# Two-stage conditioned transformer: differential attention, Fourier mixing and mixer layers

A Trainium2 kernel in raw Bass, and a series of changes to it. Each change is traced through the code, then its result is given.

The program is written once into five queues: SP issues the DMAs, and each compute engine has a `Lane` whose items wait on tokens (a semaphore and a count) of earlier items. Weight blocks stream through the four slots of `RAW`; a block is either split by ACT and DVE into a high part in `WH` and a low part in `WL`, or consumed by `gemv`, which reduces it against `CB` into the modulation columns `MOD`. PE forms each weight product as three float32r matmuls into a ring of six PSUM banks, while `PG` and `PN` keep two more banks for attention values and for statistics. `Slots`, `Ring` and the `stream` tables record the release tokens of the buffers they hand out, and the next owner names them in its waits. The first stage runs feed-forward blocks, differential attention and Fourier mixing on `X` and `Y` held in SBUF, and `second` finishes with the mixer layers.

## The inputs

The reference program's inputs, by name, type and shape:

~~~text
x: float32 [1, 512, 1024]
c: float32 [1, 1024]
ctx: float32 [1, 256, 1024]
c_ctx: float32 [1024]
norm_g: float32 [2, 3, 1024]
w_mod: float32 [2, 1024, 9216]
b_mod: float32 [2, 9216]
ffn1_w_gu: float32 [2, 1024, 5632]
ffn1_w_d: float32 [2, 2816, 1024]
ffn2_w_gu: float32 [2, 1024, 5632]
ffn2_w_d: float32 [2, 2816, 1024]
attn_w_qkv: float32 [1, 1024, 3072]
attn_w_o: float32 [1, 1024, 1024]
attn_q_g: float32 [1, 64]
attn_k_g: float32 [1, 64]
attn_lam_q1: float32 [1, 64]
attn_lam_k1: float32 [1, 64]
attn_lam_q2: float32 [1, 64]
attn_lam_k2: float32 [1, 64]
attn_sub_g: float32 [1, 128]
fourier_w: float32 [1, 1024, 1024]
ln_in_g_2: float32 [1024]
ln_in_b_2: float32 [1024]
w_in_2: float32 [2, 1024, 1888]
conv_a_w_2: float32 [2, 31, 256]
conv_a_b_2: float32 [2, 256]
ln_a_g_2: float32 [2, 256]
ln_a_b_2: float32 [2, 256]
qk_norm_q_2: float32 [2, 64]
qk_norm_k_2: float32 [2, 64]
sgu_ln_g_2: float32 [2, 256]
sgu_ln_b_2: float32 [2, 256]
sgu_w_2: float32 [2, 4, 128, 128]
sgu_b_2: float32 [2, 4, 128]
mla_q_norm_2: float32 [2, 192]
mla_w_uq_2: float32 [2, 192, 384]
mla_kv_norm_2: float32 [2, 128]
mla_w_ukv_2: float32 [2, 128, 512]
w_out_2: float32 [2, 1024, 1024]
ln_mix_g_2: float32 [2, 1024]
ln_mix_b_2: float32 [2, 1024]
ffn_w_up_2: float32 [2, 1024, 5632]
ffn_conv_w_2: float32 [2, 3, 5632]
ffn_conv_b_2: float32 [2, 5632]
ffn_w_down_2: float32 [2, 2816, 1024]
ln_ffn_g_2: float32 [2, 1024]
ln_ffn_b_2: float32 [2, 1024]
~~~

## The kernel

This version passes the check below. Parts that the changes do not touch are left out, as marked.

~~~python
import math
from contextlib import ExitStack
import numpy as np
import concourse.bass as bass
from concourse import mybir
F = mybir.dt.float32
R = mybir.dt.float32r
ALU = mybir.AluOpType
ACT = mybir.ActivationFunctionType
AXX = mybir.AxisListType.X
NX, NY, NT = 512, 256, 768
FT = 22
NRAW, NHL = 4, 4
UPB = 8
ALPHA = 4 ** 0.25
VEC1 = [("ng", 96), ("bm", 288), ("qg", 1), ("kg", 1), ("sg", 1), ("lam", 256)]
VEC2 = [("lig", 8), ("lib", 8)] + [(n + str(l), k) for l in range(2) for n, k in (
    ("caw", 62), ("cab", 2), ("lag", 2), ("lab", 2), ("gq", 1), ("gk", 1), ("mq", 2), ("mkv", 1),
    ("lmg", 8), ("lmb", 8), ("fcw", 132), ("fcb", 44), ("lfg", 8), ("lfb", 8))]
def offsets(spec):
    out, n = {}, 0
    for name, k in spec:
        out[name] = (n, k)
        n += k
    return out, n
V1, NV1 = offsets(VEC1)
V2, NV2 = offsets(VEC2)
class Lane:
    def __init__(self, sem):
        self.sem, self.n, self.items, self.seen = sem, 0, [], {}
    def put(self, make, *need, sig=True):
        waits = {}
        for sem, val in need:
            if self.seen.get(sem.name, 0) < val:
                self.seen[sem.name] = val
                waits[sem.name] = (sem, val)
        self.items.append((list(waits.values()), make, sig))
        if sig:
            self.n += 1
            return (self.sem, self.n)
    def run(self, eng):
        for waits, make, sig in self.items:
            for sem, val in waits:
                eng.wait_ge(sem, val)
            ins = make(eng)
            if sig:
                ins.then_inc(self.sem, 1)
class Slots:
    def __init__(self, aps):
        self.aps, self.rel, self.pos = aps, [()] * len(aps), 0
    def take(self):
        i = self.pos % len(self.aps)
        self.pos += 1
        rel, self.rel[i] = self.rel[i], None
        assert rel is not None
        return i, self.aps[i], rel
    def give(self, i, *toks):
        self.rel[i] = toks
class Bank:
    def __init__(self, ring, i, n, ap, rel):
        self.ring, self.i, self.n, self.ap, self.rel, self.tok = ring, i, n, ap, rel, None
    def __getitem__(self, k):
        return self.ap[k]
    def free(self, *toks):
        for j in range(self.i, self.i + self.n):
            self.ring.rel[j] = toks
class Ring:
    def __init__(self, ps, n):
        self.ps, self.nb, self.pos, self.rel = ps, n, 0, [()] * n
    def take(self, n=1):
        self.pos += -self.pos % n
        i = self.pos % self.nb
        self.pos += n
        assert None not in self.rel[i:i + n]
        rel = tuple(t for j in range(i, i + n) for t in self.rel[j])
        self.rel[i:i + n] = [None] * n
        return Bank(self, i, n, self.ps[:, i * 512:(i + n) * 512], rel)
def program(nc, wst, vec1, vec2, cst, rope, rope96, xT, yT, sg, cb, out, nblk, raws=None, stop=99):
    ctx = ExitStack()
    base = (nc.sbuf_base + 63) // 64 * 64
    def at(name, off, n, dt=F):
        return nc.alloc_sbuf_tensor_at(name, [128, n], dt, offset=base + off)
    OX, OY, OHH, OHL, OAH, OAL = 0, 16384, 24576, 49152, 73728, 98304
    ORAW, OWH, OWL, OG, OPT, OM = 122880, 139264, 155648, 172032, 184320, 196608
    Xt = at("X", OX, 4096)
    Yt = at("Y", OY, 2048)
    HH = at("HH", OHH, 6144, R)
    HL = at("HL", OHL, 6144, R)
    AH = at("AH", OAH, 6144, R)
    AL = at("AL", OAL, 6144, R)
    RAW = at("RAW", ORAW, NRAW * 1024)
    WH = at("WH", OWH, NHL * 1024, R)
    WL = at("WL", OWL, NHL * 1024, R)
    Gt = at("G", OG, 3072)
    PTH = at("PTH", OPT, 1536, R)
    PTL = at("PTL", OPT + 6144, 1536, R)
    mpos = [OM]
    def misc(name, n, dt=F):
        o = mpos[0]
        mpos[0] = (o + 4 * n + 31) // 32 * 32
        assert base + mpos[0] <= nc.sbuf_usable_end, (name, mpos)
        return at(name, o, n, dt)
    CST = misc("CST", 643)
    ROPE = misc("ROPE", 1024)
    VA = misc("VA", NV1)
    MOD = misc("MOD", 288)
    ACC = misc("ACC", 768)
    SM = misc("SM", 8 * 32)
    MH = misc("MH", 16)
    ST = misc("ST", 8 * 8)
    LM = misc("LM", 8)
    SGV = misc("SGV", 1)
    A2t = at("A2t", OPT + 8192, 512)
    OF = at("OF", OAH, 4096)
    QKV = [[at(f"QKV{s}{i}", OAH + 16384 + s * 16384 + i * 8192, 2048, R) for i in range(2)] for s in range(2)]
    VB = at("VB", OY, NV2)
    R96 = at("R96", OY + 4096, 1024)
    HT1 = at("HT1", OHH + 16384, 2048)
    HT2 = at("HT2", OHL + 16384, 2048)
    AT1 = at("AT1", OAH + 16384, 2048)
    AT2 = at("AT2", OAL + 16384, 2048)
    HM = at("HM", OHH, 4096)
    CQH = at("CQH", OHL, 1024, R)
    CQL = at("CQL", OHL + 4096, 1024, R)
    CKH = at("CKH", OHL + 8192, 512, R)
    CKL = at("CKL", OHL + 10240, 512, R)
    PTF = at("PTF", OPT, 3072)
    ps_t = ctx.enter_context(nc.psum_tensor("PS", [128, 4096], F))
    PS = ps_t[:, :]
    def sem(name):
        return ctx.enter_context(nc.semaphore(name))
    pe, act, dve, pool = (Lane(sem(n)) for n in ("s_pe", "s_act", "s_dve", "s_pool"))
    sp = Lane(None)
    s_raw = [sem(f"s_raw{i}") for i in range(NRAW)]
    s_c, s_xy, s_v2, s_sg, s_out, s_cb, s_rope = (sem(n) for n in ("s_c", "s_xy", "s_v2", "s_sg", "s_out", "s_cb", "s_rope"))
    ring = Ring(PS, 6)
    PG, PN = PS[:, 3072:3584], PS[:, 3584:4096]
    st = {"pg": (), "pn": (), "acc": None, "accuse": (), "huse": (), "ause": ()}
    ones, bd, ident = CST[:, 640:641], CST[:, 641:643], CST[:, 0:128]
    permA, permB = CST[:, 128:256], CST[:, 256:384]
    COS, SIN = ROPE[:, 0:512], ROPE[:, 512:1024]
    C96, S96 = R96[:, 0:512], R96[:, 512:1024]
    def X(m):
        return Xt[:, m * 512:(m + 1) * 512]
    def Y(m):
        return Yt[:, m * 256:(m + 1) * 256]
    def v1(name, i=0, n=1):
        return VA[:, V1[name][0] + i:V1[name][0] + i + n]
    def v2(name, i=0, n=1):
        return VB[:, V2[name][0] + i:V2[name][0] + i + n]
    def f32(ap):
        return ap.bitcast(F)
    ndma = {}
    def load(sem_, dst, src, *need):
        sp.put(lambda e: e.dma_start(dst, src).then_inc(sem_, 16), *need, sig=False)
        ndma[sem_.name] = ndma.get(sem_.name, 0) + 16
        return (sem_, ndma[sem_.name])
    def act_fn(o, i, fn, *need, bias=None, scale=None, accum=None):
        kw = {}
        if bias is not None:
            kw["bias"] = bias
        if scale is not None:
            kw["scale"] = scale
        if accum is not None:
            kw["accum_out"] = accum
        return act.put(lambda e: e.activation(o, i, fn, **kw), *need)
    def tt(o, a, b, op, *need, lane=None):
        return (lane or dve).put(lambda e: e.tensor_tensor(o, a, b, op), *need)
    def ts(o, a, s1, s2, op0, op1, *need, lane=None):
        if s2 is None:
            return (lane or dve).put(lambda e: e.tensor_scalar(o, a, s1, None, op0), *need)
        return (lane or dve).put(lambda e: e.tensor_scalar(o, a, s1, s2, op0, op1), *need)
    def stt(o, a, s, b, op0, op1, *need):
        return dve.put(lambda e: e.scalar_tensor_tensor(out=o, in0=a, scalar=s, in1=b, op0=op0, op1=op1), *need)
    def mm(o, l, r, start, stop, *need, sig=False):
        return pe.put(lambda e: e.matmul(o, l, r, start=start, stop=stop), *need, sig=sig)
    def split(src, hi, lo, need, lane=None):
        t = act_fn(hi, src, ACT.Copy, *need)
        return tt(lo, src, f32(hi), ALU.subtract, t, *need, lane=lane)
    descs = []
    stream = {"split": 0, "rel": {}, "lo": {}, "dma": 0, "ahead": False}
    hlb, cnt = [], 0
    for raw_ in raws or ():
        hlb.append(cnt)
        cnt += not raw_
    def advance(b):
        while raws and stream["split"] < nblk:
            s = stream["split"]
            if s > b and (not stream["ahead"] or hlb[s] >= NHL and hlb[s] - NHL not in stream["rel"]):
                break
            while stream["dma"] < min(s + NRAW, nblk):
                d = stream["dma"]
                if d == NRAW:
                    load_first()
                need = stream["lo"][d - NRAW] if d >= NRAW else ()
                load(s_raw[d % NRAW], RAW[:, (d % NRAW) * 1024:(d % NRAW + 1) * 1024], wst[d], *need)
                stream["dma"] += 1
            raw = RAW[:, (s % NRAW) * 1024:(s % NRAW + 1) * 1024]
            here = (s_raw[s % NRAW], 16 * (s // NRAW + 1))
            if raws[s]:
                stream["lo"][s] = gemv(*raws[s], raw, here)
            else:
                h = hlb[s] % NHL
                hi, lo = WH[:, h * 1024:(h + 1) * 1024], WL[:, h * 1024:(h + 1) * 1024]
                need = [here, stream["rel"][hlb[s] - NHL]] if hlb[s] >= NHL else [here]
                stream["lo"][s] = (split(raw, hi, lo, need),)
            stream["split"] += 1
    class Unit:
        def __init__(self, desc, n=1):
            j = len(descs)
            assert j % UPB + n <= UPB
            descs.extend(desc)
            b = self.b = j // UPB
            advance(b)
            self.h = hlb[b] if raws else 0
            o = (self.h % NHL) * 1024 + (j % UPB) * 128
            self.hi, self.lo = WH[:, o:o + 128 * n], WL[:, o:o + 128 * n]
            self.tok = stream["lo"].get(b, ((s_c, 0),))[0]
            self.last = (j + n) % UPB == 0
        def used(self, tok):
            if self.last:
                stream["rel"][self.h] = tok
    def align():
        while len(descs) % UPB:
            descs.append(())
    def W(name, l, r0, c0, nr=128, ncol=128, dc=0):
        return [((name, l, r0, c0, nr, ncol, dc),)]
    def mm3(o, u, x, start, stop, need, K=128, sig=False):
        hi, lo = x
        mm(o, u.hi[0:K], hi, start, False, *need)
        mm(o, u.hi[0:K], lo, False, False)
        return mm(o, u.lo[0:K], hi, False, stop, sig=sig)
    def lin(units, xs, N, bk=None, outap=None, need=()):
        bk = bk or ring.take(2 if N > 512 else 1)
        chunks = [(c, min(c + 512, N)) for c in range(0, N, 512)]
        K = len(xs)
        for k in range(K):
# ... lines 238 to 240 left out
            for c, d in chunks:
                last = (c, d) == chunks[-1] and (k == K - 1 or u.last)
                t = mm3(bk[:, c:d], u, (hi[0:rows, c:d], lo[0:rows, c:d]), k == 0, k == K - 1, nd, rows, sig=last)
                nd = []
            if t:
# ... lines 246 to 248 left out
    def lin_many(tiles, xs, N):
        bks = [ring.take(2 if N > 512 else 1) for _ in tiles]
        chunks = [(c, min(c + 512, N)) for c in range(0, N, 512)]
        K = len(xs)
        for k in range(K):
            hi, lo, ready, rows = xs[k]
            for units, bk in zip(tiles, bks):
                u = Unit(units[k])
                nd = [u.tok, ready] + (list(bk.rel) if k == 0 else [])
                for c, d in chunks:
                    last = d == N and (k == K - 1 or u.last)
                    t = mm3(bk[:, c:d], u, (hi[0:rows, c:d], lo[0:rows, c:d]), k == 0, k == K - 1, nd, rows, sig=last)
                    nd = []
# ... lines 262 to 265 left out
    def lin_tok(u_list, xs, ntile, width, bk):
        t = None
        for i in range(ntile):
            for k, u in enumerate(u_list):
# ... lines 270 to 274 left out
                mm(o, hi[:, s], u.lo, False, False)
                t = mm(o, lo[:, s], u.hi, False, k == len(u_list) - 1, sig=(i == ntile - 1))
        for u in u_list:
            u.used(t)
        bk.tok = t
    small = Slots([SM[:, i * 32:(i + 1) * 32] for i in range(8)])
    class Stat:
        def __init__(self, srcs, ntok, ng, inv, eps):
            nt = ntok // 128
            for t in range(nt):
                for i, (ap, K, sel, toks) in enumerate(srcs):
                    tk = mm(PN[:, t * ng:(t + 1) * ng], ap[0:K, t * 128:(t + 1) * 128], sel[0:K, :],
                            i == 0, i == len(srcs) - 1, *toks, *st["pn"], sig=(t == nt - 1 and i == len(srcs) - 1))
            self.read = tk
            self.i, sm, rel = small.take()
            n = nt * ng
            self.nt, self.ng = nt, ng
            if eps is None:
                self.tok = ts(sm[:, 0:n], PN[:, 0:n], inv, None, ALU.mult, None, tk, *rel)
                st["pn"] = (self.tok,)
                self.r = sm[:, 0:n]
            else:
                t1 = ts(sm[:, 0:n], PN[:, 0:n], inv, eps, ALU.mult, ALU.add, tk, *rel)
                st["pn"] = (t1,)
                self.r, self.sm = sm[:, 16:16 + n], sm
                self.tok = tt(self.r, sm[:, 0:n], MH[:, 0:n], ALU.pow, t1, s_mh, *rel, lane=pool)
        def spread(self, buf=None, *need):
            bk = ring.take(2 if self.nt > 4 else 1)
            tok = self.tok
            if self.ng == 2:
                n = self.nt * 2
                wide = self.r.rearrange("p (g o) -> p g o", o=1).broadcast_to([128, n, 64])
                o = buf[:, 0:n * 64].rearrange("p (g o) -> p g o", o=64)
                tok = dve.put(lambda e: e.tensor_copy(o, wide), tok, *need)
            for t in range(self.nt):
                l = self.r[:, t:t + 1].broadcast_to([128, 128]) if self.ng == 1 else buf[:, t * 128:(t + 1) * 128]
                bk.tok = mm(bk[:, t * 128:(t + 1) * 128], l, ident, True, True, tok, *bk.rel, sig=(t == self.nt - 1))
            small.give(self.i, bk.tok)
            return bk
    c_tok, rope_tok, xy_tok = (s_c, 32), (s_rope, 16), (s_xy, 32)
    def load_first():
        load(s_xy, Xt[:, :], xT)
        load(s_xy, Yt[:, :], yT)
        load(s_c, VA[:, :], vec1)
        load(s_c, CST[:, :], cst)
        load(s_rope, ROPE[:, :], rope)
    s_mh = pool.put(lambda e: e.memset(MH[:, :], -0.5))
    modtok = {}
    todo = [(l, j) for l in range(2) for j in range(72)]
    CB, PROD = PTF[:, 0:2048], PTF[:, 2048:3072]
    gv = {"c": None, "prod": (), }
    z_tok = dve.put(lambda e: e.memset(MOD[:, :], 0.0))
    gv["scr"] = [z_tok] * 3
    SCRt = at("SCR", OHL, 3072)
    SCR = [SCRt[:, i * 1024:(i + 1) * 1024] for i in range(3)]
    def load_c(*need):
        t = load(s_cb, CB, cb, *need)
        gv["c"] = act_fn(CB, CB, ACT.Silu, t)
    def mcol(l, chunk, k, s):
        o = l * 144 + (chunk * 8 + k) * 2 + s
        return MOD[:, o:o + 1]
    def gemv(l, j, raw, here):
        ch, k = j // 8, j % 8
        tok = [here, gv["c"], z_tok]
        rest, dst = (), raw
        if l == 0 and ch < 2:
            dst = SCR[ch]
            tok.append(gv["scr"][ch])
        if l == 0 and ch < 2 and k % 2:
            yo = mcol(l, ch, k, 1)
            gv["scr"][2] = dve.put(lambda e: e.tensor_tensor_reduce(SCR[2], raw, CB[:, 1024:2048], 1.0, 0.0, ALU.mult, ALU.add, yo),
                                   *tok, gv["scr"][2])
            rest = (gv["scr"][2],)
        elif l == 0 and ch < 5:
            t = tt(PROD, raw, CB[:, 1024:2048], ALU.mult, here, gv["c"], *gv["prod"], lane=pool)
            gv["prod"] = (act_fn(PROD, PROD, ACT.Copy, t, z_tok, accum=mcol(l, ch, k, 1)),)
            if ch < 2:
                rest = (t,)
            else:
                tok.append(t)
        o = mcol(l, ch, k, 0)
        t = done = dve.put(lambda e: e.tensor_tensor_reduce(dst, raw, CB[:, 0:1024], 1.0, 0.0, ALU.mult, ALU.add, o), *tok)
        if l == 0 and ch < 2:
            gv["scr"][ch] = t
        if k == 7:
            m = MOD[:, l * 144 + ch * 16:l * 144 + ch * 16 + 16]
            t = tt(m, m, v1("bm", l * 144 + ch * 16, 16), ALU.add, t, c_tok, *rest, *gv["prod"])
            if ch % 3 == 1:
                t = stt(m, m, 1.0, v1("ng", (l * 3 + ch // 3) * 16, 16), ALU.add, ALU.mult, t)
            elif ch in (2, 8):
                t = ts(m, m, 0.5, None, ALU.mult, None, t)
            modtok[l, ch] = t
        return (done, *rest)
    def gem():
        if todo:
            b = len(descs) // UPB
            descs.extend([("T", *todo.pop(0))] + [()] * (UPB - 1))
            advance(b)
    def mod_of(l, ch):
        return modtok[l, ch] if raws else (s_c, 0)
    def fill(n):
        for _ in range(n):
            gem()
    load_c()
    G = Slots([Gt[:, i * 768:(i + 1) * 768] for i in range(4)])
    xtok = [xy_tok] * 8
    ytok = [xy_tok] * 8
    def acc_sq(m, y):
        N = NT if y else NX
        if m == 0:
            t = act_fn(ACC[:, 0:512], X(0), ACT.Square, xtok[0], *st["accuse"])
            if y:
                t = act_fn(ACC[:, 512:768], Y(0), ACT.Square, ytok[0])
        else:
            i, s, rel = G.take()
            t = act_fn(s[:, 0:512], X(m), ACT.Square, xtok[m], *rel)
            if y:
                t = act_fn(s[:, 512:768], Y(m), ACT.Square, ytok[m])
            t = tt(ACC[:, 0:N], ACC[:, 0:N], s[:, 0:N], ALU.add, t, st["acc"], lane=pool)
            G.give(i, t)
        st["acc"] = t
    def acc_sum(m):
        if m == 0:
            st["acc"] = act_fn(ACC[:, 0:512], X(0), ACT.Copy, xtok[0], *st["accuse"])
        else:
            st["acc"] = tt(ACC[:, 0:512], ACC[:, 0:512], X(m), ALU.add, xtok[m], st["acc"], lane=pool)
    def hview(k, N):
        return HH[:, k * N:(k + 1) * N], HL[:, k * N:(k + 1) * N]
    def make_h(l, i, y):
        N = NT if y else NX
        S = Stat([(ACC, 128, ones, [st["acc"], c_tok])], N, 1, 1.0 / 1024, 1e-6)
        st["accuse"] = (S.read,)
        bk = S.spread()
        xs, part = [], []
        md = [mod_of(l, 3 * i), mod_of(l, 3 * i + 1)]
        for k in range(10):
            if k < 8:
                gi, s, rel = G.take()
                t = tt(s[:, 0:512], X(k), bk[:, 0:512], ALU.mult, bk.tok, xtok[k], *rel)
                if y:
                    t = tt(s[:, 512:768], Y(k), bk[:, 512:768], ALU.mult, ytok[k])
                a = act_fn(s[:, 0:512], s[:, 0:512], ACT.Identity, t, *md, scale=mcol(l, 3 * i + 1, k, 0), bias=mcol(l, 3 * i, k, 0))
                if y:
                    a = act_fn(s[:, 512:768], s[:, 512:768], ACT.Identity, scale=mcol(l, 3 * i + 1, k, 1), bias=mcol(l, 3 * i, k, 1))
                hi, lo = hview(k, N)
                part.append((gi, s, act_fn(hi, s[:, 0:N], ACT.Copy, a, *st["huse"])))
            if k == 7:
                bk.free(t)
            if k >= 2:
                gi, s, a = part[k - 2]
                hi, lo = hview(k - 2, N)
                tk = tt(lo, s[:, 0:N], f32(hi), ALU.subtract, a, *st["huse"])
                G.give(gi, tk)
                xs.append((hi, lo, tk, 128))
        return xs
    def aview(i, N):
        return AH[:, i * N:(i + 1) * N], AL[:, i * N:(i + 1) * N]
    def ffn(l, gu, dn, xs, y, ch, nfill, after):
        N = NT if y else NX
        parts = [(0, 8), (8, 7), (15, 7)] if y else [(0, 11), (11, 11)]
        for f0, nf in parts:
            axs = []
            first = []
            for i in range(nf):
                f = (f0 + i) * 128
                if f0 == 0 and i == 0:
                    first = lin_many([[W(gu, l, k * 128, c + j * 128) for k in range(8)]
                                      for j in range(1 if y else 2) for c in (0, 2816)], xs, N)
                if first:
                    g, u = first.pop(0), first.pop(0)
                else:
                    g = lin([W(gu, l, k * 128, f) for k in range(8)], xs, N)
                    u = lin([W(gu, l, k * 128, 2816 + f) for k in range(8)], xs, N)
                st["huse"] = (u.tok,)
                gi, s, rel = G.take()
                t1 = act_fn(s[:, 0:N], g[:, 0:N], ACT.Silu, g.tok, *rel)
                g.free(t1)
                t2 = tt(s[:, 0:N], u[:, 0:N], s[:, 0:N], ALU.mult, t1, u.tok)
                u.free(t2)
                hi, lo = aview(i, N)
                t4 = split(s[:, 0:N], hi, lo, [t2, *st["ause"]])
                G.give(gi, t4)
                axs.append((hi, lo, t4, 128))
                fill(nfill)
            for m in range(8):
                d = lin([W(dn, l, (f0 + i) * 128, m * 128) for i in range(nf)], axs, N)
                xtok[m] = stt(X(m), d[:, 0:512], mcol(l, ch, m, 0), X(m), ALU.mult, ALU.add, d.tok, xtok[m], mod_of(l, ch))
                if y:
                    ytok[m] = stt(Y(m), d[:, 512:768], mcol(l, ch, m, 1), Y(m), ALU.mult, ALU.add, ytok[m])
                d.free(ytok[m] if y else xtok[m])
                if f0 + nf == FT:
                    after(m)
            st["ause"] = (d.tok,)
            align_rel(d.tok)
    def align_rel(tok):
        if len(descs) % UPB:
            stream["rel"][hlb[len(descs) // UPB] if raws else 0] = tok
            align()
    def res_update(l, ch, wname, xs, after):
        first = lin_many([[W(wname, 0, k * 128, m * 128) for k in range(8)] for m in range(4)], xs, NX)
        for m in range(8):
            d = first.pop(0) if first else lin([W(wname, 0, k * 128, m * 128) for k in range(8)], xs, NX)
            xtok[m] = stt(X(m), d[:, 0:512], mcol(l, ch, m, 0), X(m), ALU.mult, ALU.add, d.tok, xtok[m], mod_of(l, ch))
            d.free(xtok[m])
            after(m)
        return d.tok
    def finish():
        toks = []
        for m in range(8):
            toks.append(load(s_out, out[:, m * 512:(m + 1) * 512], X(m), xtok[m]))
        sp.put(lambda e: e.nop(), (s_out, ndma["s_out"]), sig=False)
        assert len(descs) % UPB == 0
    def rope_mix(s, pbk, cos, sin, t2, need, n=512):
        a = tt(s[:, 0:n], s[:, 0:n], cos, ALU.mult, *need, pbk.tok)
        b = tt(t2[:, 0:n], pbk[:, 0:n], sin, ALU.mult, pbk.tok)
        pbk.free(b)
        return tt(s[:, 0:n], s[:, 0:n], t2[:, 0:n], ALU.add, a, b)
    def layer0_attention(xs):
        T = Slots([Yt[:, 0:768], Yt[:, 768:1536], ACC[:, :]])
        for i in range(3):
            T.give(i, *st["accuse"], xs[7][2])
        OSQ = Yt[:, 1536:2048]
        lamv = v1("lam", 0, 256)
        i, s, rel = T.take()
        t = tt(s[:, 0:64], lamv[:, 0:64], lamv[:, 64:128], ALU.mult, rope_tok, *rel)
        t = tt(s[:, 64:128], lamv[:, 128:192], lamv[:, 192:256], ALU.mult)
        t = dve.put(lambda e: e.tensor_reduce(LM[:, 0:2], s[:, 0:128].rearrange("p (a b) -> p a b", a=2), AXX, ALU.add), t)
        T.give(i, t)
        t = act_fn(LM[:, 2:4], LM[:, 0:2], ACT.Exp, t)
        t = tt(LM[:, 4:5], LM[:, 3:4], LM[:, 2:3], ALU.subtract, t)
        lam_tok = ts(LM[:, 5:6], LM[:, 4:5], 0.2, None, ALU.subtract, None, t)
        sg_tok = ts(SGV[:, :], v1("sg"), 0.8, None, ALU.mult, None, c_tok)
        free = [st["ause"], st["ause"]]
        class Head:
            pass
        def pieces(h):
            H = Head()
# ... lines 512 to 516 left out
            def project(col, N):
                return lin([W("attn_w_qkv", 0, k * 128, col + h * 128) for k in range(8)],
                           [(a[:, 0:N], b[:, 0:N], c, r) for a, b, c, r in xs], N)
            def evacuate(bk, N, gain):
                i, s, rel = T.take()
                j, q, rel2 = T.take()
                t = act_fn(s[:, 0:N], bk[:, 0:N], ACT.Identity, bk.tok, *rel, scale=v1(gain))
                t2 = act_fn(q[:, 0:N], bk[:, 0:N], ACT.Square, *rel2)
                bk.free(t2)
                return i, s, t, j, q, t2
            def rotate(P, N):
                i, s, t, j, q, t2 = P
                S = Stat([(q, 128, bd, [t2, c_tok])], N, 2, 1.0 / 64, 1e-6)
                pb = ring.take(1)
                pb.tok = mm(pb[:, 0:512], permA, s[:, 0:512], True, True, t, *pb.rel, sig=True)
                return S, rope_mix(s, pb, COS, SIN, q, [t, S.read])
            def a():
                H.P = evacuate(project(0, 512), 512, "qg")
            def b():
                i, s, _, j, _, _ = H.P
                S, t = rotate(H.P, 512)
                H.small = S.i
                H.scale = S.sm[:, 24:32]
                H.stok = ts(H.scale, S.r, 0.125, None, ALU.mult, None, S.tok)
                T.give(j, t)
# ... lines 542 to 559 left out
            def d():
                bk = ring.take(2)
                for kt in range(6):
                    o, i_ = bk[:, kt * 128:(kt + 1) * 128], H.vt[:, kt * 128:(kt + 1) * 128]
                    bk.tok = pe.put(lambda e, o=o, i_=i_: e.transpose(o, i_, ident), H.vtok, *bk.rel, sig=(kt == 5))
                T.give(H.vn, bk.tok)
                H.vtok = split(bk[:, 0:768], H.v[0], H.v[1], [bk.tok, *free[h % 2]])
                bk.free(H.vtok)
            return H, [a, b, c, d]
        PSL = Slots([Gt[:, i * 768:(i + 1) * 768] for i in range(4)])
# ... lines 570 to 572 left out
        def scores(H, qt):
            si, s8, rel8 = smx.take()
            P = []
            for c in range(2):
                bk = ring.take(2)
                rows = slice(c * 64, c * 64 + 64)
                q0, q1 = [a[rows, qt * 128:qt * 128 + 128] for a in H.q]
                k0, k1 = [a[rows, :] for a in H.k]
                need = [H.qtok, H.ktok, *bk.rel]
                for n, (q, k) in enumerate(((q0, k0), (q0, k1), (q1, k0))):
                    mm(bk[:, 0:512], q, k[:, 0:512], n == 0, n == 2, *need)
                    bk.tok = mm(bk[:, 512:768], q, k[:, 512:768], n == 0, n == 2, sig=(n == 2))
                pi, p, rel = PSL.take()
                r = H.scale[:, qt * 2 + c:qt * 2 + c + 1]
                t = dve.put(lambda e, bk=bk, c=c: e.tensor_reduce(s8[:, c:c + 1], bk[:, 0:768], AXX, ALU.max), bk.tok, *rel8)
                t = ts(s8[:, 2 + c:3 + c], s8[:, c:c + 1], r, -1.0, ALU.mult, ALU.mult, t, H.stok)
                t = act_fn(p, bk[:, 0:768], ACT.Exp, t, *rel, bias=s8[:, 2 + c:3 + c], scale=r, accum=s8[:, 4 + c:5 + c])
                bk.free(t)
                P.append((pi, p, t))
            if qt == 3:
                small.give(H.small, t)
            return H, qt, si, s8, P
        def combine(A):
            _, _, si, s8, P = A
            t = dve.put(lambda e: e.reciprocal(s8[:, 6:8], s8[:, 4:6]), P[1][2], P[0][2])
            t = tt(s8[:, 7:8], s8[:, 7:8], LM[:, 5:6], ALU.mult, t, lam_tok)
            p0, p1 = P[0][1], P[1][1]
            t = ts(p0, p0, s8[:, 6:7], None, ALU.mult, None, t)
            t = stt(p0, p1, s8[:, 7:8], p0, ALU.mult, ALU.add, t)
            PSL.give(P[1][0], t)
            smx.give(si, t)
            return t
        PT = [a.rearrange("p (k q) -> p k q", q=256) for a in (PTH[:, :], PTL[:, :])]
        pt = {"free": (), "tok": None}
        def transposes(A, ptok):
            _, qt, _, _, P = A
            pi, p, _ = P[0]
            bk = ring.take(2)
# ... lines 611 to 614 left out
            PSL.give(pi, bk.tok)
            half = slice((qt % 2) * 128, (qt % 2) * 128 + 128)
            pt["tok"] = split(bk[:, 0:768].rearrange("p (k q) -> p k q", q=128), PT[0][:, :, half], PT[1][:, :, half], [bk.tok, *pt["free"]])
            bk.free(pt["tok"])
        def values(H, pair):
# ... lines 620 to 626 left out
            return t
        oxs, osq = [], {"free": ()}
        def head_out(h, tok):
            o = OF[:, h * 512:(h + 1) * 512]
            t1 = act_fn(o, PG, ACT.Identity, tok, sg_tok, *st["ause"], scale=SGV[:, 0:1])
            t2 = act_fn(OSQ, PG, ACT.Square, *osq["free"])
            st["pg"] = (t2,)
            osq["tok"] = t1, t2
        def head_norm(h):
            o = OF[:, h * 512:(h + 1) * 512]
            t1, t2 = osq["tok"]
            S = Stat([(OSQ, 128, ones, [t2])], NX, 1, 1.0 / 128, 1e-6)
            osq["free"] = (S.read,)
            def scale():
                bk = S.spread()
                t = tt(o, o, bk[:, 0:512], ALU.mult, t1, bk.tok)
                bk.free(t)
                oxs.append((o, t))
            return scale
        res = []
        def head_split():
            h = len(res)
            o, t = oxs[h]
            hi, lo = hview(h, NX)
            res.append((hi, lo, split(o, hi, lo, [t, *st["huse"]]), 128))
        H, todo_p = pieces(0)
        for f in todo_p:
            f()
        pend = None
        def close(part):
            A, ptok = pend
            G_, qt = A[0], A[1]
            if part == 0:
                transposes(A, ptok)
            elif qt % 2:
                t = values(G_, qt // 2)
                if qt == 3:
                    head_out(G_.i, t)
                    free[G_.i % 2] = (t,)
        for h in range(8):
            nxt, todo_p = pieces(h + 1) if h < 7 else (None, [])
            for qt in range(4):
                A = scores(H, qt)
                if pend:
                    close(0)
                norm = head_norm(h - 1) if qt == 1 and h else None
                ptok = combine(A)
                if todo_p:
                    todo_p.pop(0)()
                if norm:
                    norm()
                if pend:
                    close(1)
                if h == 7:
                    for _ in range(2):
                        if len(res) < len(oxs):
                            head_split()
                pend = A, ptok
            if h < 7:
                H = nxt
        close(0)
        close(1)
        head_norm(7)()
        while len(res) < 8:
            head_split()
        st["ause"] = (res[7][2], (pe.sem, pe.n))
        for i in range(4):
            G.give(i, *PSL.rel[i])
        st["accuse"] = tuple(x for r in T.rel for x in r)
        return res
    def fourier(xs):
        fx = []
        for r in range(2):
            us = [Unit([(("cg", 0, k * 128, c * 128, 128, 128, 0),) for c in range(4)], 4) for k in range(2)]
            utok = {}
            for g in range(2):
                for t4 in range(4):
# ... lines 704 to 710 left out
                    o = (t4 * 2 + g) * 512
                    tk = split(bk[:, :], AH[:, o:o + 512], AL[:, o:o + 512], [bk.tok, *st["ause"]])
                    bk.free(tk)
                    utok[t4, g] = tk
# ... lines 715 to 717 left out
            for t4 in range(4):
                us = [Unit([((n, 0, t4 * 128, c * 128, 128, 128, 0),) for c in range(4)], 4) for n in ("cs", "ss")]
                for f in range(4):
                    g, half = f // 2, f % 2
                    for n in range(2):
                        o = (t4 * 2 + g) * 512 + n * 256 + half * 128
                        uh, ul = AH[:, o:o + 128], AL[:, o:o + 128]
                        a, z = t4 == 0 and n == 0, t4 == 3 and n == 1
                        mm(bks[f][:, :], uh, us[n].hi, a, False, us[n].tok, utok[t4, g], *bks[f].rel)
                        mm(bks[f][:, :], uh, us[n].lo, False, False)
# ... lines 728 to 730 left out
            for f in range(4):
                if r == 0:
                    hi, lo = (a[:, 4096 + f * 512:4096 + (f + 1) * 512] for a in (AH, AL))
                else:
                    hi, lo = hview(f, NX)
                tk = split(bks[f][:, :], hi, lo, [bks[f].tok, *st["ause"], *(() if r == 0 else (step1,))])
                bks[f].free(tk)
                fx.append((hi, lo, tk, 128))
            st["ause"] = (bks[3].tok,)
            step1 = bks[3].tok
        return fx
    def stop_at(n):
        if stop == n:
            finish()
            return True
        return False
    def body():
        for m in range(8):
            fill(2)
            if m >= 2:
                acc_sq(m - 2, True)
        acc_sq(6, True)
        acc_sq(7, True)
        stream["ahead"] = True
        advance(len(descs) // UPB)
        xs = make_h(0, 0, True)
        ffn(0, "ffn1_w_gu", "ffn1_w_d", xs, True, 2, 2, lambda m: acc_sq(m, True))
        if stop_at(1):
            return
        while len(todo) > 144 - 64:
            gem()
        xs = make_h(0, 1, True)
        ox = layer0_attention(xs)
        load_c((pe.sem, pe.n))
        st["huse"] = (res_update(0, 5, "attn_w_o", ox, lambda m: acc_sq(m, False)),)
        if stop_at(2):
            return
        fill(8)
        xs = make_h(0, 2, False)
        ffn(0, "ffn2_w_gu", "ffn2_w_d", xs, False, 8, 2, lambda m: acc_sq(m, False))
        xs = make_h(1, 0, False)
        ffn(1, "ffn1_w_gu", "ffn1_w_d", xs, False, 2, 2, lambda m: acc_sq(m, False))
        while todo:
            gem()
        xs = make_h(1, 1, False)
        fx = fourier(xs)
        t = res_update(1, 5, "fourier_w", fx, lambda m: acc_sq(m, False))
        st["huse"] = st["ause"] = (t,)
        if stop_at(3):
            return
        xs = make_h(1, 2, False)
        ffn(1, "ffn2_w_gu", "ffn2_w_d", xs, False, 8, 0, acc_sum)
        if stop_at(4):
            return
        second()
        finish()
    def second():
        v2_tok = load(s_v2, VB[:, :], vec2, xtok[7])
        v2_tok = load(s_v2, R96[:, :], rope96)
        bufs = {}
        def layer_norm(g, b, h):
            S = Stat([(ACC, 128, ones, [st["acc"]])], NX, 1, 1.0 / 1024, None)
            summed = st["acc"]
            bk = S.spread()
            A2 = A2t[:, :]
            acc = {0: None, 1: None}
# ... lines 797 to 816 left out
            S = Stat([(ACC, 128, ones, [acc[0]]), (A2, 128, ones, [acc[1]])], NX, 1, 1.0 / 1024, 1e-5)
# ... lines 818 to 887 left out
    def mixer(l, xs, v2_tok):
        win = "w_in_2"
        QT = [HT1[:, 0:512], HT1[:, 512:1024]]
        KT, VG = HT1[:, 1024:1536], HT1[:, 1536:2048]
        MQ = [HT2[:, i * 512:(i + 1) * 512] for i in range(2)]
        MK = [HT2[:, 1024 + i * 512:1536 + i * 512] for i in range(2)]
        VM, CQ = AT1[:, 0:1024], [AT1[:, 1024:1536], AT1[:, 1536:2048]]
        CK, KR, U = AT2[:, 0:512], AT2[:, 512:1024], [AT2[:, 1024:1536], AT2[:, 1536:2048]]
        SV = PTF[:, 2048:3072]
        AP = [HM[:, i * 544:i * 544 + 542] for i in range(2)]
        CA = [HM[:, 1088 + i * 512:1600 + i * 512] for i in range(2)]
        SGL, SGW, SGB = HM[:, 2112:2624], HM[:, 2624:3136], HM[:, 3136:3392]
        ause = st["ause"]
        PSL = Slots([PTF[:, 1024 + i * 512:1536 + i * 512] for i in range(2)])
        PTS = Slots([PTF[:, i * 512:(i + 1) * 512] for i in range(2)])
        smx = Slots([ST[:, i * 8:(i + 1) * 8] for i in range(8)])
        def hs(cols):
            return [W(win, l, k * 128, c, 128, n, d) for k in range(8) for c, n, d in [cols]]
        def two(c0, c1):
            return [[((win, l, k * 128, c0, 128, 64, 0), (win, l, k * 128, c1, 128, 64, 64))] for k in range(8)]
        def plain(units, dst, N=512, fn=ACT.Copy, need=(), **kw):
            bk = lin(units, xs, N)
            t = act_fn(dst, bk[:, 0:512], fn, bk.tok, *need, **kw)
            return bk, t
# ... lines 912 to 914 left out
        P = {}
# ... lines 916 to 939 left out
        QK = []
# ... lines 941 to 954 left out
        for n in range(3):
            dst, t, i, s, t2 = QK[n]
            S = Stat([(s, 128, bd, [t2])], NX, 2, 1.0 / 64, 1e-6)
# ... lines 958 to 1000 left out
        def conv(n):
            for _ in range(n):
                if taps:
                    k, i = taps.pop(0)
                    ct[i] = stt(CA[i], AP[i][:, k:k + 512], v2(f"caw{l}", i * 31 + k), CA[i], ALU.mult, ALU.add, ct[i])
# ... lines 1006 to 1044 left out
        mfree = [st["huse"], st["huse"]]
        def scores(q, k, scale, need):
            si, s8, rel8 = smx.take()
            bk = ring.take(1)
            bk.tok = mm(bk[:, :], q, k, True, True, *need, *bk.rel, sig=True)
            pi, p, rel = PSL.take()
            t = dve.put(lambda e: e.tensor_reduce(s8[:, 0:1], bk[:, :], AXX, ALU.max), bk.tok, *rel8)
            t = ts(s8[:, 1:2], s8[:, 0:1], -scale, None, ALU.mult, None, t)
            t = act_fn(p, bk[:, :], ACT.Exp, t, *rel, bias=s8[:, 1:2], scale=scale, accum=s8[:, 2:3])
            bk.free(t)
            t = dve.put(lambda e: e.reciprocal(s8[:, 3:4], s8[:, 2:3]), t)
            t = ts(p, p, s8[:, 3:4], None, ALU.mult, None, t)
            smx.give(si, t)
            return pi, p, t, s8
        ob = {}
        def values(A, vcol, vt, rows, qt):
            pi, p, ptok, _ = A
            bk = ring.take(1)
# ... lines 1063 to 1073 left out
            ob["tok"] = t
        def o_tile(i, src, need):
            hi, lo = aview(i, NX)
            tk = split(src, hi, lo, [*need, *ause])
            ox[i] = (hi, lo, tk, 128)
            return tk
# ... lines 1080 to 1094 left out
        for n, (kind, h, qt) in enumerate(steps):
            if kind == "g":
                rows = slice((h // 2) * 64, (h // 2) * 64 + 64)
                A = scores(QT[h % 2][rows, qt * 128:(qt + 1) * 128], KT[rows, :], 0.125, [QK[h % 2], QK[2]])
            else:
                A = scores(MQ[h % 2][:, qt * 128:(qt + 1) * 128], MK[h % 2], 96 ** -0.5, mh[h])
# ... lines 1101 to 1126 left out
        S = Stat([(CA[i], 128, ones, [ct[i]]) for i in range(2)], NX, 1, 1.0 / 256, None)
# ... lines 1128 to 1134 left out
        S = Stat([(s, 128, ones, [t]) for _, s, t in sq], NX, 1, 1.0 / 256, 1e-5)
# ... lines 1136 to 1156 left out
    def _(e):
        for waits, make, _ in sp.items:
            for s, v in waits:
                e.wait_ge(s, v)
            make(e)
    @block.tensor
    def _(e):
        pe.run(e)
    @block.scalar
    def _(e):
        act.run(e)
    @block.vector
    def _(e):
        dve.run(e)
    @block.gpsimd
    def _(e):
        pool.run(e)
# ... lines 1174 to 1189 left out
    def angles(d, half):
        inv = (np.float32(10000.0) ** (-(np.arange(half, dtype=np.float32) / np.float32(half)))).astype(np.float32)
        return (pos[d // (2 * half)] * inv[d % half]).astype(np.float32)
# ... lines 1193 to 1209 left out
STOP = 99
def kernel(**inputs):
# ... lines 1212 to 1215 left out
    def make(nblk, raws):
        nc = bacc.Bacc("TRN2", target_bir_lowering=False, num_devices=1)
        def dt(name, shape, kind="ExternalInput"):
            return nc.dram_tensor(name, shape, F, kind=kind).ap()
        args = (dt("wst", (nblk, 128, 1024)), dt("vec1", (128, NV1)), dt("vec2", (128, NV2)), dt("cst", (128, 643)),
                dt("rope", (128, 1024)), dt("rope96", (128, 1024)), dt("xT", (128, 4096)), dt("yT", (128, 2048)),
                dt("sg", (2, 128, 1280)), dt("cb", (128, 2048)), dt("out", (128, 4096), "ExternalOutput"))
        return nc, program(nc, *args, nblk, raws, STOP)
# ... lines 1224 to 1227 left out
    def cols(v):
        return np.asarray(v).reshape(-1, 128).T
# ... lines 1230 to 1239 left out
    def put(vec, table, name, arr):
        o, n = table[name]
        vec[0:arr.shape[0], o:o + n] = arr
    put(vec1, V1, "ng", np.repeat(cols(a["norm_g"]), 2, axis=1))
    put(vec1, V1, "bm", np.repeat(cols(a["b_mod"]), 2, axis=1))
    put(vec1, V1, "qg", np.tile(a["attn_q_g"][0], 2)[:, None])
    put(vec1, V1, "kg", np.tile(a["attn_k_g"][0], 2)[:, None])
# ... lines 1247 to 1253 left out
    for l in range(2):
# ... lines 1255 to 1260 left out
        put(vec2, V2, "gq" + s, np.tile(a["qk_norm_q_2"][l], 2)[:, None])
        put(vec2, V2, "gk" + s, np.tile(a["qk_norm_k_2"][l], 2)[:, None])
# ... lines 1263 to 1271 left out
    def feat(x, n):
        return np.ascontiguousarray(x.T.reshape(8, 128, n).transpose(1, 0, 2).reshape(128, 8 * n))
# ... lines 1274 to 1281 left out
~~~

## The check

Each version is built for the chip and then run in the instruction-level simulator with its race detector on. The run must end, and the outputs must be finite and agree with the reference within bounds. A version can fail by a data race (a PSUM bank conflict among them), a semaphore race, a deadlock, NaN or inf, wrong values, a read of memory that it has not written, or a refusal by the build. The simulator fills memory that was never written with NaN and refuses most reads of bytes that still belong to an earlier tile.

## Change 1, to the kernel above

~~~diff
--- before.py
+++ after.py
@@ -192,7 +192,7 @@
                 d = stream["dma"]
                 if d == NRAW:
                     load_first()
-                need = stream["lo"][d - NRAW] if d >= NRAW else ()
+                need = [stream["lo"][d - NRAW]] if d >= NRAW else []
                 load(s_raw[d % NRAW], RAW[:, (d % NRAW) * 1024:(d % NRAW + 1) * 1024], wst[d], *need)
                 stream["dma"] += 1
             raw = RAW[:, (s % NRAW) * 1024:(s % NRAW + 1) * 1024]
@@ -203,7 +203,7 @@
                 h = hlb[s] % NHL
                 hi, lo = WH[:, h * 1024:(h + 1) * 1024], WL[:, h * 1024:(h + 1) * 1024]
                 need = [here, stream["rel"][hlb[s] - NHL]] if hlb[s] >= NHL else [here]
-                stream["lo"][s] = (split(raw, hi, lo, need),)
+                stream["lo"][s] = split(raw, hi, lo, need)
             stream["split"] += 1
     class Unit:
         def __init__(self, desc, n=1):
@@ -215,7 +215,7 @@
             self.h = hlb[b] if raws else 0
             o = (self.h % NHL) * 1024 + (j % UPB) * 128
             self.hi, self.lo = WH[:, o:o + 128 * n], WL[:, o:o + 128 * n]
-            self.tok = stream["lo"].get(b, ((s_c, 0),))[0]
+            self.tok = stream["lo"].get(b, (s_c, 0))
             self.last = (j + n) % UPB == 0
         def used(self, tok):
             if self.last:
@@ -322,11 +322,9 @@
     modtok = {}
     todo = [(l, j) for l in range(2) for j in range(72)]
     CB, PROD = PTF[:, 0:2048], PTF[:, 2048:3072]
-    gv = {"c": None, "prod": (), }
+    gv = {"c": None, "prod": (), "last": {}}
     z_tok = dve.put(lambda e: e.memset(MOD[:, :], 0.0))
-    gv["scr"] = [z_tok] * 3
-    SCRt = at("SCR", OHL, 3072)
-    SCR = [SCRt[:, i * 1024:(i + 1) * 1024] for i in range(3)]
+    PROD2 = at("PROD2", OHL, 1024)
     def load_c(*need):
         t = load(s_cb, CB, cb, *need)
         gv["c"] = act_fn(CB, CB, ACT.Silu, t)
@@ -336,35 +334,24 @@
     def gemv(l, j, raw, here):
         ch, k = j // 8, j % 8
         tok = [here, gv["c"], z_tok]
-        rest, dst = (), raw
-        if l == 0 and ch < 2:
-            dst = SCR[ch]
-            tok.append(gv["scr"][ch])
         if l == 0 and ch < 2 and k % 2:
             yo = mcol(l, ch, k, 1)
-            gv["scr"][2] = dve.put(lambda e: e.tensor_tensor_reduce(SCR[2], raw, CB[:, 1024:2048], 1.0, 0.0, ALU.mult, ALU.add, yo),
-                                   *tok, gv["scr"][2])
-            rest = (gv["scr"][2],)
+            tok = [dve.put(lambda e: e.tensor_tensor_reduce(PROD2[:, :], raw, CB[:, 1024:2048], 1.0, 0.0, ALU.mult, ALU.add, yo), *tok)]
         elif l == 0 and ch < 5:
             t = tt(PROD, raw, CB[:, 1024:2048], ALU.mult, here, gv["c"], *gv["prod"], lane=pool)
             gv["prod"] = (act_fn(PROD, PROD, ACT.Copy, t, z_tok, accum=mcol(l, ch, k, 1)),)
-            if ch < 2:
-                rest = (t,)
-            else:
-                tok.append(t)
+            tok.append(t)
         o = mcol(l, ch, k, 0)
-        t = done = dve.put(lambda e: e.tensor_tensor_reduce(dst, raw, CB[:, 0:1024], 1.0, 0.0, ALU.mult, ALU.add, o), *tok)
-        if l == 0 and ch < 2:
-            gv["scr"][ch] = t
+        t = done = dve.put(lambda e: e.tensor_tensor_reduce(raw, raw, CB[:, 0:1024], 1.0, 0.0, ALU.mult, ALU.add, o), *tok)
         if k == 7:
             m = MOD[:, l * 144 + ch * 16:l * 144 + ch * 16 + 16]
-            t = tt(m, m, v1("bm", l * 144 + ch * 16, 16), ALU.add, t, c_tok, *rest, *gv["prod"])
+            t = tt(m, m, v1("bm", l * 144 + ch * 16, 16), ALU.add, t, c_tok, *gv["prod"])
             if ch % 3 == 1:
                 t = stt(m, m, 1.0, v1("ng", (l * 3 + ch // 3) * 16, 16), ALU.add, ALU.mult, t)
             elif ch in (2, 8):
                 t = ts(m, m, 0.5, None, ALU.mult, None, t)
             modtok[l, ch] = t
-        return (done, *rest)
+        return done
     def gem():
         if todo:
             b = len(descs) // UPB
@@ -752,7 +739,6 @@
         acc_sq(6, True)
         acc_sq(7, True)
         stream["ahead"] = True
-        advance(len(descs) // UPB)
         xs = make_h(0, 0, True)
         ffn(0, "ffn1_w_gu", "ffn1_w_d", xs, True, 2, 2, lambda m: acc_sq(m, True))
         if stop_at(1):
~~~

The change drops the SCR buffers, makes gemv reduce into raw in place, adds PROD2 at OHL, keeps one release token per block, and removes an advance call from body. Two things are to be checked: whether each reduce that overwrites raw, and each reload of RAW, follows every read of that slot, and whether every PROD2 write is ordered before later PROD2 writes and before make_h writes HL.

A block in `gemv` has at most one read of `raw` ahead of the reduce that writes it in place. For `l == 0`, `ch < 2` and odd `k` that read is the DVE reduce into `PROD2`, and its token becomes all of `tok`. For the other blocks with `l == 0` and `ch < 5` it is the Pool product, joined by `tok.append(t)`. The in-place reduce waits for either one, and `gemv` returns its token as `done`. A weight block stores the DVE subtract of `split`, which waits for the ACT copy. One token in `need = [stream["lo"][d - NRAW]]` therefore stands behind every read of the slot.

`PROD2` is the first 4096 bytes of `HL`. Its eight writers, odd `k` in chunks 0 and 1, are all queued by the sixteen `gem` calls before `make_h`. The Trainium skill (VectorE: DVE Perf Modes) does not count DVE order alone as a fence, but each write is followed on DVE by its block's in-place reduce, which waits for its token. The next `PROD2` write and `tt(lo, ...)` of `make_h` come later on that queue, behind those waits.

Verdict: it passes the check.

Result: the version passed the check.

## Change 2, on top of change 1

~~~diff
--- before.py
+++ after.py
@@ -132,7 +132,7 @@
     pe, act, dve, pool = (Lane(sem(n)) for n in ("s_pe", "s_act", "s_dve", "s_pool"))
     sp = Lane(None)
     s_raw = [sem(f"s_raw{i}") for i in range(NRAW)]
-    s_c, s_xy, s_v2, s_sg, s_out, s_cb, s_rope = (sem(n) for n in ("s_c", "s_xy", "s_v2", "s_sg", "s_out", "s_cb", "s_rope"))
+    s_c, s_xy, s_v2, s_sg, s_out, s_cb = (sem(n) for n in ("s_c", "s_xy", "s_v2", "s_sg", "s_out", "s_cb"))
     ring = Ring(PS, 6)
     PG, PN = PS[:, 3072:3584], PS[:, 3584:4096]
     st = {"pg": (), "pn": (), "acc": None, "accuse": (), "huse": (), "ause": ()}
@@ -178,7 +178,7 @@
         t = act_fn(hi, src, ACT.Copy, *need)
         return tt(lo, src, f32(hi), ALU.subtract, t, *need, lane=lane)
     descs = []
-    stream = {"split": 0, "rel": {}, "lo": {}, "dma": 0, "ahead": False}
+    stream = {"split": 0, "rel": {}, "lo": {}, "dma": 0}
     hlb, cnt = [], 0
     for raw_ in raws or ():
         hlb.append(cnt)
@@ -186,12 +186,10 @@
     def advance(b):
         while raws and stream["split"] < nblk:
             s = stream["split"]
-            if s > b and (not stream["ahead"] or hlb[s] >= NHL and hlb[s] - NHL not in stream["rel"]):
+            if s > b and hlb[s] >= NHL and hlb[s] - NHL not in stream["rel"]:
                 break
             while stream["dma"] < min(s + NRAW, nblk):
                 d = stream["dma"]
-                if d == NRAW:
-                    load_first()
                 need = [stream["lo"][d - NRAW]] if d >= NRAW else []
                 load(s_raw[d % NRAW], RAW[:, (d % NRAW) * 1024:(d % NRAW + 1) * 1024], wst[d], *need)
                 stream["dma"] += 1
@@ -311,13 +309,9 @@
                 bk.tok = mm(bk[:, t * 128:(t + 1) * 128], l, ident, True, True, tok, *bk.rel, sig=(t == self.nt - 1))
             small.give(self.i, bk.tok)
             return bk
-    c_tok, rope_tok, xy_tok = (s_c, 32), (s_rope, 16), (s_xy, 32)
-    def load_first():
-        load(s_xy, Xt[:, :], xT)
-        load(s_xy, Yt[:, :], yT)
-        load(s_c, VA[:, :], vec1)
-        load(s_c, CST[:, :], cst)
-        load(s_rope, ROPE[:, :], rope)
+    c_tok = None
+    for dst, src in ((VA[:, :], vec1), (CST[:, :], cst), (ROPE[:, :], rope)):
+        c_tok = load(s_c, dst, src)
     s_mh = pool.put(lambda e: e.memset(MH[:, :], -0.5))
     modtok = {}
     todo = [(l, j) for l in range(2) for j in range(72)]
@@ -363,6 +357,10 @@
         for _ in range(n):
             gem()
     load_c()
+    if raws:
+        advance(0)
+    load(s_xy, Xt[:, :], xT)
+    xy_tok = load(s_xy, Yt[:, :], yT)
     G = Slots([Gt[:, i * 768:(i + 1) * 768] for i in range(4)])
     xtok = [xy_tok] * 8
     ytok = [xy_tok] * 8
@@ -483,7 +481,7 @@
         OSQ = Yt[:, 1536:2048]
         lamv = v1("lam", 0, 256)
         i, s, rel = T.take()
-        t = tt(s[:, 0:64], lamv[:, 0:64], lamv[:, 64:128], ALU.mult, rope_tok, *rel)
+        t = tt(s[:, 0:64], lamv[:, 0:64], lamv[:, 64:128], ALU.mult, c_tok, *rel)
         t = tt(s[:, 64:128], lamv[:, 128:192], lamv[:, 192:256], ALU.mult)
         t = dve.put(lambda e: e.tensor_reduce(LM[:, 0:2], s[:, 0:128].rearrange("p (a b) -> p a b", a=2), AXX, ALU.add), t)
         T.give(i, t)
@@ -733,12 +731,8 @@
         return False
     def body():
         for m in range(8):
-            fill(2)
-            if m >= 2:
-                acc_sq(m - 2, True)
-        acc_sq(6, True)
-        acc_sq(7, True)
-        stream["ahead"] = True
+            acc_sq(m, True)
+        fill(16)
         xs = make_h(0, 0, True)
         ffn(0, "ffn1_w_gu", "ffn1_w_d", xs, True, 2, 2, lambda m: acc_sq(m, True))
         if stop_at(1):
~~~

The change replaces load_first with loads of VA, CST and ROPE on s_c up front, calls advance(0) before loading Xt and Yt, drops the ahead flag, and runs acc_sq before fill(16). Two things are to be checked: whether no work queued by advance(0) depends on the later s_xy loads, and whether c_tok covers all three s_c loads for every reader of VA, CST and ROPE.

`advance(0)` finds `hlb` 0 for the sixteen blocks of `fill(16)`, so its loop runs past them and through the first weight blocks until `hlb[s]` is 4 and key 0 is missing from `stream["rel"]`. Apart from tokens made inside their own block, those items name `here`, `gv["c"]`, `z_tok`, `gv["prod"]`, `c_tok` and, for a load, `stream["lo"][d - NRAW]`. Each belongs to an item already queued, and none is on `s_xy`. SP therefore gets through these loads to `Xt` and `Yt`, and the squares of `acc_sq`, queued after them, receive their 32.

`load` counts 16 per call, so the loop leaves `c_tok` at 48. The Trainium skill (DMA: Bandwidth & Descriptors) says only the full count shows that all data landed, and 48 needs all three loads. DVE first waits for it at the bias add of block 7, ahead of its reads of `ng`, `lam`, `COS` and `SIN`. PE waits for it in the first `Stat` of `make_h`, ahead of `ident`, `bd` and `permA`. ACT reads `v1(gain)` after `bk.tok`, a PE token behind that wait.

Verdict: it passes the check.

Result: the version passed the check.

## Change 3, on top of change 2

~~~diff
--- before.py
+++ after.py
@@ -132,7 +132,7 @@
     pe, act, dve, pool = (Lane(sem(n)) for n in ("s_pe", "s_act", "s_dve", "s_pool"))
     sp = Lane(None)
     s_raw = [sem(f"s_raw{i}") for i in range(NRAW)]
-    s_c, s_xy, s_v2, s_sg, s_out, s_cb = (sem(n) for n in ("s_c", "s_xy", "s_v2", "s_sg", "s_out", "s_cb"))
+    s_c, s_xy, s_v2, s_sg, s_out, s_cb, s_rope = (sem(n) for n in ("s_c", "s_xy", "s_v2", "s_sg", "s_out", "s_cb", "s_rope"))
     ring = Ring(PS, 6)
     PG, PN = PS[:, 3072:3584], PS[:, 3584:4096]
     st = {"pg": (), "pn": (), "acc": None, "accuse": (), "huse": (), "ause": ()}
@@ -622,12 +622,10 @@
             t1, t2 = osq["tok"]
             S = Stat([(OSQ, 128, ones, [t2])], NX, 1, 1.0 / 128, 1e-6)
             osq["free"] = (S.read,)
-            def scale():
-                bk = S.spread()
-                t = tt(o, o, bk[:, 0:512], ALU.mult, t1, bk.tok)
-                bk.free(t)
-                oxs.append((o, t))
-            return scale
+            bk = S.spread()
+            t = tt(o, o, bk[:, 0:512], ALU.mult, t1, bk.tok)
+            bk.free(t)
+            oxs.append((o, t))
         res = []
         def head_split():
             h = len(res)
@@ -654,12 +652,11 @@
                 A = scores(H, qt)
                 if pend:
                     close(0)
-                norm = head_norm(h - 1) if qt == 1 and h else None
+                if qt == 1 and h:
+                    head_norm(h - 1)
                 ptok = combine(A)
                 if todo_p:
                     todo_p.pop(0)()
-                if norm:
-                    norm()
                 if pend:
                     close(1)
                 if h == 7:
@@ -671,7 +668,7 @@
                 H = nxt
         close(0)
         close(1)
-        head_norm(7)()
+        head_norm(7)
         while len(res) < 8:
             head_split()
         st["ause"] = (res[7][2], (pe.sem, pe.n))
~~~

The change folds the deferred scale closure into head_norm, so spread and the OF multiply are queued before combine, and creates an s_rope semaphore. Two things are to be checked: whether the bank taken by spread and the small slot given back there carry complete release tokens for their next users, and whether the PE and DVE queues can still advance with spread ahead of combine and the popped piece.

Here `nt` is 4, so `spread` takes one bank and fills it with four matmuls. The bank's one reader is `t = tt(o, o, bk[:, 0:512], ALU.mult, t1, bk.tok)`, which waits for the fourth matmul, and `bk.free(t)` registers that reader. In the small slot DVE writes columns 0 to 3, Pool reads them and writes 16 to 19, and the four matmuls read 16 to 19. `small.give(self.i, bk.tok)` leaves the fourth matmul's token. The Trainium skill (TensorE: Matmul & The Clock Gate) states that matmuls start and complete in program order, so it covers all four, and they waited for Pool, which waited for DVE. A later `Stat` puts `*rel` on its DVE write and on any Pool write. Both releases are complete.

On PE the `PN` matmuls precede the spread, and on DVE `t1` precedes the multiply. The spread needs the `pow` and its bank's `Exp` token, and both rest on items queued earlier. `combine` and the popped piece stand behind the multiply, and nothing in front waits for either, so both queues advance.

Verdict: it passes the check.

Result: the version passed the check.

## Change 4, on top of change 1

~~~diff
--- before.py
+++ after.py
@@ -186,12 +186,10 @@
     def advance(b):
         while raws and stream["split"] < nblk:
             s = stream["split"]
-            if s > b and (not stream["ahead"] or hlb[s] >= NHL and hlb[s] - NHL not in stream["rel"]):
+            if s > b and hlb[s] >= NHL and hlb[s] - NHL not in stream["rel"]:
                 break
             while stream["dma"] < min(s + NRAW, nblk):
                 d = stream["dma"]
-                if d == NRAW:
-                    load_first()
                 need = [stream["lo"][d - NRAW]] if d >= NRAW else []
                 load(s_raw[d % NRAW], RAW[:, (d % NRAW) * 1024:(d % NRAW + 1) * 1024], wst[d], *need)
                 stream["dma"] += 1
~~~

The change removes the ahead test from advance, so blocks beyond b are taken whenever their WH and WL slots permit, and removes the load_first call at d == NRAW. Two things are to be checked: whether gemv blocks taken early find CB, PROD and their RAW slot ready, and whether Xt, Yt, VA, CST and ROPE are loaded so that s_xy, s_c and s_rope reach the values waited for.

The first `gem` calls `advance(0)`. Blocks 0 to 15 have `hlb` 0, so the loop now goes on past `b`. `load_c()` has set `gv["c"]`, users of `PROD` are chained by `gv["prod"]`, and each reload names `stream["lo"][d - NRAW]`. The early products and reduces have what they read.

`c_tok` is the constant `(s_c, 32)`. The loads on `s_c` exist only inside `load_first`, and the diff removes its one call, so `s_c` stays at 0. On DVE the memset is item 1, and blocks 0 to 7 add one reduce for even `k` and two for odd `k`, items 2 to 13. Block 7 then queues the bias add with `c_tok` as item 14, which never starts.

Block 8's reduce, item 15, stands behind it. `wst[12]` waits for that reduce, so SP halts too, and no SP item adds to `s_c`. `Xt` and `Yt` are also never loaded, but the squares of `acc_sq` stand on ACT behind the copy for block 12, which lacks its data, so that fault is not reached. The queues stay parked.

Verdict: it deadlocks.

Result: the version deadlocked.

~~~text
DeadlockException: Deadlock detected!
simulate(): machine quiescent with 17 timeline(s) still parked — deadlock:
  Core 0: DVE is stuck at I-22328 (EventSemaphore, just before kernel.py:168): s_c (Sem108) is 0 and must be >= 32. Nothing found on this core adds to it.
  Core 0: SP is stuck at I-115 (DMACopy, kernel.py:155): s_dve (Sem102) is 13 and must be >= 15. DVE I-22329 (TensorTensor, kernel.py:168) would add 1, but comes 1 instruction after I-22328, where DVE is stuck; 2544 more instructions would add to it.
~~~
